# A change to a kernel

A Trainium2 kernel in Tile for eight cores. Each change is traced through the code before it is run; then its result is given, and at the end why.

## The inputs

From the reference program:

~~~python
D_MODEL = 1024
BATCH = 1
SEQ = 2048
DEPTH = 1
N_META = 16
BLK = 128
META_BLK = BLK
MLA_HEADS = 6
MLA_Q_RANK = 256
MLA_KV_RANK = 128
MLA_NOPE = 64
MLA_ROPE = 32
MLA_V = 64
ROPE_THETA = 10000.0
DIFF_HEADS = 4
DIFF_QK = 32
DIFF_V = 2 * DIFF_QK
SWA_HEADS = 6
SWA_KV_HEADS = 2
SWA_HD = 64
WINDOW = 128
REL_BUCKETS = 32
REL_MAX_DIST = 128
N_BIAS_HEADS = DIFF_HEADS + SWA_HEADS
D_FF = -(-(8 * D_MODEL) // (3 * 256)) * 256
NEG_INF = -1e30
IN_WIDTHS = (MLA_Q_RANK, MLA_KV_RANK, MLA_ROPE,
             DIFF_HEADS * 2 * DIFF_QK, DIFF_HEADS * 2 * DIFF_QK, DIFF_HEADS * DIFF_V,
             SWA_HEADS * SWA_HD, SWA_KV_HEADS * SWA_HD, SWA_KV_HEADS * SWA_HD)
D_IN = sum(IN_WIDTHS)
IN_OFFSETS = tuple(sum(IN_WIDTHS[:i + 1]) for i in range(len(IN_WIDTHS) - 1))
D_MIX = MLA_HEADS * MLA_V + DIFF_HEADS * DIFF_V + SWA_HEADS * SWA_HD
kernel_name = "hymba_mla_diff_swa_hybrid"
_drawn_inputs = setup_float32
def setup_float32(seed: int = 0) -> dict:
    key = jax.random.key(0)
    ks = jax.random.split(key, 20)
    n = jax.random.normal
    f32 = jnp.float32
    return {
        "x": n(ks[0], (BATCH, SEQ, D_MODEL), f32),
        "meta_tokens": n(ks[1], (N_META, D_MODEL), f32),
        "rel_bias": 0.5 * n(ks[2], (REL_BUCKETS, N_BIAS_HEADS), f32),
        "attn_norm": 1.0 + 0.02 * n(ks[3], (DEPTH, D_MODEL), f32),
        "w_in": n(ks[4], (DEPTH, D_MODEL, D_IN), f32) * D_MODEL ** -0.5,
        "mla_q_norm": 1.0 + 0.02 * n(ks[5], (DEPTH, MLA_Q_RANK), f32),
        "mla_w_qb": n(ks[6], (DEPTH, MLA_Q_RANK, MLA_HEADS * (MLA_NOPE + MLA_ROPE)), f32) * MLA_Q_RANK ** -0.5,
        "mla_kv_norm": 1.0 + 0.02 * n(ks[7], (DEPTH, MLA_KV_RANK), f32),
        "mla_w_kvb": n(ks[8], (DEPTH, MLA_KV_RANK, MLA_HEADS * (MLA_NOPE + MLA_V)), f32) * MLA_KV_RANK ** -0.5,
        "diff_lambda": 0.1 * n(ks[9], (DEPTH, 4, DIFF_QK), f32),
        "diff_subln": 1.0 + 0.02 * n(ks[10], (DEPTH, DIFF_V), f32),
        "swa_sinks": n(ks[11], (DEPTH, SWA_HEADS), f32),
        "w_out": n(ks[12], (DEPTH, D_MIX, D_MODEL), f32) * D_MIX ** -0.5,
        "ffn_norm": 1.0 + 0.02 * n(ks[13], (DEPTH, D_MODEL), f32),
        "w_gate": n(ks[14], (DEPTH, D_MODEL, D_FF), f32) * D_MODEL ** -0.5,
        "w_up": n(ks[15], (DEPTH, D_MODEL, D_FF), f32) * D_MODEL ** -0.5,
        "w_down": n(ks[16], (DEPTH, D_FF, D_MODEL), f32) * D_FF ** -0.5,
        "final_norm": 1.0 + 0.02 * n(ks[17], (D_MODEL,), f32),
    }
def setup_float32(seed=0):
    import zlib
    import numpy as np
    out = dict(_drawn_inputs(seed))
    spreads = {}
    factors = {'attn_norm': 3.677,
     'mla_q_norm': 8.0,
     'mla_kv_norm': 8.0,
     'diff_lambda': 5.975,
     'diff_subln': 27.655,
     'swa_sinks': 64.0,
     'ffn_norm': 11.41,
     'final_norm': 23.696}
    for name, (base, spread) in spreads.items():
        noise = np.random.default_rng([zlib.crc32(name.encode()), seed]).standard_normal(out[name].shape)
        drawn = base * np.exp(spread * noise) if base else spread * noise
        out[name] = __import__('jax').numpy.asarray(drawn.astype(out[name].dtype))
    for name, factor in factors.items():
        out[name] = (out[name] * factor).astype(out[name].dtype)
    return out
def setup_inputs():
    return {k: jnp.asarray(v).astype(jnp.bfloat16) for k, v in setup_float32(0).items()}
~~~

## The kernel

This version passes the check below. Parts that the changes do not touch are left out, as marked.

~~~python
import math
from contextlib import ExitStack
import numpy as np
import concourse.bass as bass
import concourse.tile as tile
from concourse import mybir
BF = mybir.dt.bfloat16
F16 = mybir.dt.float16
F32 = mybir.dt.float32
ALU = mybir.AluOpType
AF = mybir.ActivationFunctionType
AX = mybir.AxisListType
NM = 1040
L = 2080
B0 = NM - 15
NEG = -30000.0
GROUPS = [list(range(8))]
EPS = 1e-6
def input_shard_spec():
    return {}
def _bucket(n):
    n = np.maximum(n, 0)
    nf = np.maximum(n, 16).astype(np.float32)
    large = 16 + (np.log(nf / np.float32(16)) / np.float32(math.log(8.0)) * np.float32(16)).astype(np.int32)
    large = np.minimum(large, 31)
    return np.where(n < 16, n, large)
def _tables():
    oh = np.zeros((8, 34, L), np.float16)
    for c in range(8):
        n = NM - np.arange(L) + 16 * c
        b = _bucket(n)
        oh[c, b, np.arange(L)] = 1.0
        oh[c, 32] = n < 0
        oh[c, 33] = n >= 128
    inv = 10000.0 ** (-np.arange(0, 32, 2, dtype=np.float64) / 32)
    def rope(pos, scale):
        a = pos[..., None] * inv
        c, s = np.cos(a), np.sin(a)
        return np.concatenate([c, c, -s, s], -1) * scale
    rr = np.zeros((8, 128, 2, 2, 64), np.float32)
    q = np.arange(256)
    for c in range(8):
        g, i = 15 - q // 16, 15 - q % 16
        pos = 16 + 128 * g + 16 * c + i
        rr[c, :, 0] = rope(pos, 96 ** -0.5).reshape(2, 128, 64).transpose(1, 0, 2)
        rr[c, :, 1] = rope(16 + 256 * c + q, 1.0).reshape(2, 128, 64).transpose(1, 0, 2)
    rm = rope(np.arange(16), 1.0).astype(np.float32)
    return oh, rr, rm
def kernel(tc, ins, outs):
    nc = tc.nc
    V, S, P, PE, SY = nc.vector, nc.scalar, nc.gpsimd, nc.tensor, nc.sync
    out = outs[0]
# ... lines 53 to 64 left out
    tab = nc.dram_tensor("bias_tab", [17, L], F16)
    pid = SY.partition_id()
    def tabap(off, dims):
        return bass.AP(tensor=tab, offset=off, ap=dims)
    flip = [0]
    def ev(o, i, scale=None, eng=None):
        if eng is None:
            eng = flip[0] % 2
            flip[0] += 1
        if eng == 0:
            if scale is None:
                V.tensor_copy(o, i)
            else:
                V.tensor_scalar(o, i, scale, None, ALU.mult)
        else:
            if scale is None:
                S.copy(o, i)
            elif isinstance(scale, float):
                S.mul(o, i, scale)
            else:
                S.activation(o, i, AF.Copy, scale=scale)
    with ExitStack() as top:
        pp = top.enter_context(tc.psum_pool(name="ps", bufs=1))
        pers = top.enter_context(tc.sbuf_pool(name="pers", bufs=1))
        def st():
            return pp.tile([128, 512], F32, name="st", tag="st", bufs=3)
        def mx():
            return pp.tile([128, 512], F32, name="mx", tag="mx", bufs=2)
        def po():
            return pp.tile([128, 512], F32, name="po", tag="po", bufs=2)
        def ms():
            return pp.tile([128, 512], F32, name="ms", tag="ms", bufs=1)
        xq = pers.tile([128, 2, 1024], BF, name="xq")
        hsb = pers.tile([128, 2, 1024], F32, name="hsb")
        ids = pers.tile([128, 2, 128], F16, name="ids")
        yT = pers.tile([128, 8, 256], F16, name="yT")
        mhalf = pers.tile([128, 1], F32, name="mhalf")
        fg = pers.tile([128, 8], BF, name="fg")
        fgf = pers.tile([128, 8], F32, name="fgf")
        IDN, REV = ids[:, 0, :], ids[:, 1, :]
        ap_ = top.enter_context(tc.sbuf_pool(name="attn", bufs=1))
        win = ap_.tile([128, 8, 1408], BF, name="win", tag="KT")
        scr = ap_.tile([128, 11264], F16, name="scr", tag="VA")
# ... lines 108 to 115 left out
        KD = ap_.tile([65, 8, 4 * 256], F16, name="KD", tag="KD")
        SK = ap_.tile([65, 8, 2 * 256], F16, name="SK", tag="SK")
        VB = ap_.tile([128, 8, 2 * 576], F16, name="VB", tag="VB")
        KTm = ap_.tile([97, 6, 128], F16, name="KTm")
        KDm = ap_.tile([65, 4, 128], F16, name="KDm")
        SKm = ap_.tile([65, 2, 128], F16, name="SKm")
        Vm = ap_.tile([128, 2, 576], F16, name="Vm")
        QT = ap_.tile([97, 6, 256], F16, name="QT")
        QD = ap_.tile([65, 2, 4, 256], F16, name="QD", tag="QD")
        QB = ap_.tile([65, 4, 4, 128], F16, name="QB", tag="QB")
        QG = ap_.tile([65, 2, 16, 64], F16, name="QG")
        BT = ap_.tile([128, 11, 32], F16, name="BT")
        BTM = ap_.tile([128, 32], F16, name="BTM")
        BTD = ap_.tile([128, 4, 112], F16, name="BTD")
        MK = ap_.tile([128, 1024], F16, name="MK")
        DB = ap_.tile([128, 4, 640], F16, name="DB", tag="DB")
        SB = ap_.tile([128, 2, 2, 416], F16, name="SB")
        BTS = ap_.tile([128, 2, 2, 64], F16, name="BTS")
        BM = ap_.tile([128, 2, 2, 64], F16, name="BM")
        lam = ap_.tile([128, 1], F32, name="lam")
        subg = ap_.tile([128, 1], F32, name="subg")
        e2 = ap_.tile([128, 2], F16, name="e2")
        eb = ap_.tile([128, 2], BF, name="eb")
        NG = ap_.tile([128, 2, 2, 128], F16, name="NG")
        NGD = ap_.tile([128, 2, 4, 128], F16, name="NGD", tag="NGD")
        NGS = ap_.tile([128, 8, 128], F16, name="NGS")
        mid = ExitStack()
        pj = mid.enter_context(tc.sbuf_pool(name="proj", bufs=1))
        win2 = pj.tile([128, 8, 416], BF, name="win2")
        xTk = pj.tile([128, 8, 272], F16, name="xTk")
        xTq = pj.tile([128, 8, 256], F16, name="xTq")
        wkv = pj.tile([128, 768], BF, name="wkv")
        wqb = pj.tile([128, 2, 576], BF, name="wqb")
        rr = pj.tile([128, 2, 2, 64], F32, name="rr")
        rm = pj.tile([16, 64], F32, name="rm")
        Ks = pj.tile([96, 6, 256], F16, name="Ks")
        VsA = pj.tile([128, 2, 576], F16, name="VsA")
        gT = pj.tile([128, 8], BF, name="gT")
        gq = pj.tile([128, 2], BF, name="gq")
        gkv = pj.tile([128, 1], BF, name="gkv")
        wiv = ins["w_in"][0].rearrange("(k p) n -> p k n", p=128)
        x2 = ins["x"]
        for t in range(2):
            SY.dma_start(xk[:, t, :], bass.AP(tensor=x2, offset=pid * (256 * 1024) + t * 131072, ap=[[1024, 128], [1, 1024]]))
        SY.dma_start(oh, d_oh[bass.ds(pid, 1), :, :].rearrange("o p a -> p (o a)"))
        S.dma_start(ids[:], d_id[:, :, :])
        rb = pj.tile([32, 10], BF, name="rb")
        rb31 = pj.tile([32, 4], BF, name="rb31")
        S.dma_start(rb[:], ins["rel_bias"][:, :])
        S.dma_start(rb31[:], bass.AP(tensor=ins["rel_bias"], offset=310, ap=[[0, 32], [1, 4]]))
        wb = pj.tile([34, 17], F16, name="wb")
# ... lines 167 to 170 left out
        for t in range(2):
            SY.dma_start(xq[:, t, :], bass.AP(tensor=x2, offset=pid * (16 * 1024) + t * 8 * 131072, ap=[[128 * 1024, 8], [1024, 16], [1, 1024]]))
        SY.dma_start(win[:, :, 1152:1408], wiv[:, :, 1568:1824])
        SY.dma_start(win[:, :, 0:256], wiv[:, :, 416:672])
        SY.dma_start(win2[:], wiv[:, :, 0:416])
        SY.dma_start(win[:, :, 768:1152], wiv[:, :, 1184:1568])
        ssk = pj.tile([128, 3], F32, name="ssk")
        css = pj.tile([128, 3], F32, name="css")
        skb = pj.tile([128, 2], BF, name="skb")
# ... lines 180 to 211 left out
        def rstd_of(ss, n, width):
            V.tensor_scalar(ss, ss, 1.0 / width, EPS, ALU.mult, ALU.add)
            P.tensor_tensor(ss, ss, mhalf[0:n].broadcast_to(list(ss.shape)), ALU.pow)
        def sq_dve(junk_, src, acc):
            V.tensor_tensor_reduce(junk_, src, src, 1.0, 0.0, ALU.mult, ALU.add, acc)
        gTf = pj.tile([128, 8], F32, name="gTf")
        V.tensor_copy(gTf[:], gT[:])
        S.activation(xn_[0], xk[:, 0, :], AF.Square, accum_out=ssk[:, 0:1])
        sq_dve(xn_[1], xk[:, 1, :], ssk[:, 1:2])
        S.activation(xn_[2][0:16, :], xm, AF.Square, accum_out=ssk[0:16, 2:3])
        rstd_of(ssk[:], 128, 1024)
        V.tensor_scalar(xn_[0], xk[:, 0, :], ssk[:, 0:1], None, ALU.mult)
        V.tensor_scalar(xn_[1], xk[:, 1, :], ssk[:, 1:2], None, ALU.mult)
        S.activation(xn_[2][0:16, :], xm, AF.Copy, scale=ssk[0:16, 2:3])
        V.memset(NGS[:].rearrange("p a b -> p (a b)"), 0.0)
        for k in range(8):
            t_ = st() if k % 2 else mx()
            tv = t_[:].bitcast(F16)
            for t in range(2):
# ... lines 231 to 236 left out
        for r in range(5):
            t_ = st()
            PE.matmul(t_[64:81, 0:416], lhsT=wb[:], rhs=oh[:, r * 416:(r + 1) * 416], start=True, stop=True, tile_position=(0, 64))
            ev(tabs[:, r * 416:(r + 1) * 416], t_[64:81, 0:416])
# ... lines 241 to 252 left out
        SY.dma_start(gq[:], ins["mla_q_norm"][0].rearrange("(k p) -> p k", p=128))
        SY.dma_start(rr[:], d_rr[bass.ds(pid, 1), :, :, :, :].rearrange("o p a b c -> p (o a) b c"))
        SY.dma_start(rm[:], d_rm[:, :])
        SY.dma_start(wqb[:], ins["mla_w_qb"][0].rearrange("(k p) n -> p k n", p=128))
        toks = ((0, 128), (128, 256), (256, 272))
        for gr in range(2):
            t_ = st()
            for k in range(8):
                PE.matmul(t_[:, 0:272], lhsT=win[:, k, 256 + gr * 128:384 + gr * 128], rhs=xTk[:, k, :], start=k == 0, stop=k == 7)
            for hl in range(2):
                sl = slice(64 * hl, 64 * hl + 64)
                ev(KDs[:, 2 * gr + hl, :], t_[sl, 0:256], eng=gr)
                ev(KDm[0:64, 2 * gr + hl, 0:16], t_[sl, 256:272], eng=gr)
        def put_v(dst, src, n, eng):
            dst = dst.rearrange("p (r y e) -> p r y e", y=3, e=64)
            sv = src.rearrange("p (r y e) -> p r y e", y=2, e=64)
            for y in range(2):
                ev(dst[0:n, :, 2 * y, :], sv[:, :, y, :], eng=eng)
        for t, (a, b) in enumerate(toks):
            n = b - a
            t_ = st()
            for k in range(8):
                PE.matmul(t_[0:n, 0:256], lhsT=xTk[:, k, a:b], rhs=win[:, k, 512:768], start=k == 0, stop=k == 7)
            for k in range(8):
                PE.matmul(t_[0:n, 256:384], lhsT=xTk[:, k, a:b], rhs=win[:, k, 1280:1408], start=k == 0, stop=k == 7)
            put_v(VsB[:, t, :] if t < 2 else Vm[:, 1, :], t_[0:n, 0:384], n, (t + 1) % 2)
        t_ = st()
        for k in range(8):
            PE.matmul(t_[:, 0:272], lhsT=win[:, k, 1152:1280], rhs=xTk[:, k, :], start=k == 0, stop=k == 7)
        for G in range(2):
            ev(SKs[:, G, :], t_[64 * G:64 * G + 64, 0:256], eng=0)
            ev(SKm[0:64, G, 0:16], t_[64 * G:64 * G + 64, 256:272], eng=0)
        with tc.collective(replica_groups=GROUPS, shared_outs=[KD[0:64], SK[0:64], VB[:]], sems=3) as cc:
            s1, s2, s3 = cc.sems
            def bc_(cc, o, i, sem):
                return cc.remote_dma_broadcast_einops(o, i, remote_sem=sem, repeat="R p f -> S p R f")
            n1 = bc_(cc, KD[0:64], KDs.rearrange("p a b -> p (a b)"), s1)
            n3 = bc_(cc, VB[:], VsB.rearrange("p a b -> p (a b)"), s3)
            n2 = bc_(cc, SK[0:64], SKs.rearrange("p a b -> p (a b)"), s2)
            cc.wait_inc(s1, n1, acquire=[KD[0:64]])
            cc.wait_inc(s2, n2, acquire=[SK[0:64]])
            cc.wait_inc(s3, n3, acquire=[VB[:]])
        ssq = pj.tile([128, 2], F32, name="ssq")
        S.activation(xn_[0], xq[:, 0, :], AF.Square, accum_out=ssq[:, 0:1])
        sq_dve(xn_[1], xq[:, 1, :], ssq[:, 1:2])
        rstd_of(ssq[:], 128, 1024)
        V.tensor_scalar(xn_[0], xq[:, 0, :], ssq[:, 0:1], None, ALU.mult)
        S.activation(xn_[1], xq[:, 1, :], AF.Copy, scale=ssq[:, 1:2])
        for k in range(8):
            t_ = st() if k % 2 else mx()
            tv = t_[:].bitcast(F16)
            PE.transpose(tv[:, 0:128], xn_[1][:, k * 128:(k + 1) * 128], REV)
            PE.transpose(tv[:, 128:256], xn_[0][:, k * 128:(k + 1) * 128], REV)
            ev(xTq[:, k, :], tv[:, 0:256], gTf[:, k:k + 1])
        for gr in range(2):
            t_ = st()
            for k in range(8):
                PE.matmul(t_[:, 0:256], lhsT=win[:, k, gr * 128:gr * 128 + 128], rhs=xTq[:, k, :], start=k == 0, stop=k == 7)
            for hl in range(2):
                for c in range(2):
                    r0 = 64 * hl + 32 * c
                    ev(QB[32 * c:32 * c + 32, 2 * gr + hl, :, 64 * c:64 * c + 64], t_[r0:r0 + 32, 0:256].rearrange("p (u n) -> p u n", u=4), 32 ** -0.5, eng=gr)
        for c in range(2):
            for h in range(4):
# ... lines 317 to 319 left out
        for m in range(3):
            t_ = st()
            for k in range(8):
                PE.matmul(t_[:, 0:256], lhsT=win[:, k, 768 + m * 128:896 + m * 128], rhs=xTq[:, k, :], start=k == 0, stop=k == 7)
            for z in range(2):
                hh = 2 * m + z
                G, h = hh // 3, hh % 3
                ev(QG[0:64, G, :, h * 16:h * 16 + 16], t_[64 * z:64 * z + 64, 0:256].rearrange("p (g i) -> p g i", i=16), 0.125, eng=m % 2)
        dl = pj.tile([128, 4, 32], BF, name="dl")
        SY.dma_start(dl[:].rearrange("p a b -> p (a b)"), bass.AP(tensor=ins["diff_lambda"], offset=0, ap=[[0, 128], [1, 128]]))
        dl2 = pj.tile([128, 2, 32], F32, name="dl2")
        dls = pj.tile([128, 2], F32, name="dls")
        for z in range(2):
            V.tensor_tensor(dl2[:, z, :], dl[:, 2 * z, :], dl[:, 2 * z + 1, :], ALU.mult)
        V.tensor_reduce(dls[:], dl2[:], axis=AX.X, op=ALU.add)
        S.activation(dls[:], dls[:], AF.Exp)
        V.tensor_tensor(lam[:], dls[:, 0:1], dls[:, 1:2], ALU.subtract)
        V.tensor_scalar(lam[:], lam[:], 0.8 - 0.6, -1.0, ALU.add, ALU.mult)
        sgb = pj.tile([128, 1], BF, name="sgb")
        for z_ in range(2):
            SY.dma_start(sgb[64 * z_:64 * z_ + 64, :], ins["diff_subln"][0].rearrange("(p o) -> p o", o=1))
        V.tensor_scalar(subg[:], sgb[:], 1.0 - (0.8 - 0.6), None, ALU.mult)
        for kind in range(2):
            for z in range(2):
                special = kind == 1 and z == 1
                n_ = 384 if kind == 0 else 256
                o = B0 - 256 + 128 * z if kind == 0 else B0 - 128 + 128 * z
                for G in range(2):
                    r0 = 4 + 3 * G
                    dst = SB[64 * z:64 * z + 48, kind, G, :]
                    SY.dma_start(dst[:, 32:32 + n_], tabap(r0 * L + o, [[L, 3], [1, 16], [1, n_]]))
                    SY.dma_start(dst[:, 0:16], tabap((r0 + 7) * L + (B0 - 16 if special else B0 - 144), [[L, 3], [1, 16], [1, 16]]))
        for G in range(2):
            for z, o in ((0, B0 - 128), (1, B0)):
# ... lines 354 to 364 left out
        skr = pj.tile([1, 2, 48], BF, name="skr")
        SY.dma_start(skr[:].rearrange("p a (h i) -> p (a h) i", h=3), bass.AP(tensor=ins["swa_sinks"], offset=0, ap=[[6, 1], [1, 6], [0, 16]]))
        skf = pj.tile([1, 2, 48], F16, name="skf")
# ... lines 368 to 372 left out
        KT = ap_.tile([97, 8, 6 * 256], F16, name="KT", tag="KT")
        VA = ap_.tile([128, 8, 2 * 576], F16, name="VA", tag="VA")
        def mla_prep():
            SY.dma_start(KT[96:97].rearrange("p a b -> p (a b)"), d_one[:, :])
            gqf = pj.tile([128, 2], F32, name="gqf")
            V.tensor_copy(gqf[:], gq[:])
            gkvf = pj.tile([128, 1], F32, name="gkvf")
            V.tensor_copy(gkvf[:], gkv[:])
            junk = pj.tile([128, 256], F16, name="junk")
            cn = pj.tile([128, 3, 128], F16, name="cn")
            kr = pj.tile([128, 3, 32], F16, name="kr")
            r1 = pj.tile([128, 2, 32], F32, name="r1")
            r2 = pj.tile([128, 2, 32], F32, name="r2")
# ... lines 386 to 393 left out
            krf = pj.tile([128, 3, 32], F32, name="krf")
# ... lines 395 to 398 left out
            for t, (a, b) in enumerate(toks):
                n = b - a
                V.tensor_scalar(cn[0:n, t, :], ckr[0:n, t, 0:128], css[0:n, t:t + 1], None, ALU.mult)
            def rope(dst, src, tb, tmp1, tmp2):
                P.tensor_tensor(tmp1, src, tb(0, 32), ALU.mult)
                P.tensor_tensor(tmp2[..., 0:16], src[..., 16:32], tb(32, 48), ALU.mult)
                P.tensor_tensor(tmp2[..., 16:32], src[..., 0:16], tb(48, 64), ALU.mult)
                P.tensor_tensor(dst, tmp1, tmp2, ALU.add)
# ... lines 407 to 409 left out
            cT = pj.tile([128, 272], F16, name="cT")
# ... lines 411 to 433 left out
            with tc.collective(replica_groups=GROUPS, shared_outs=[KT[0:96], VA[:]], sems=2) as cc:
                s1, s2 = cc.sems
                n1 = bc_(cc, KT[0:96], Ks[:].rearrange("p a b -> p (a b)"), s1)
                n2 = bc_(cc, VA[:], VsA[:].rearrange("p a b -> p (a b)"), s2)
                cc.wait_inc(s1, n1, acquire=[KT[0:96]])
                cc.wait_inc(s2, n2, acquire=[VA[:]])
            yield
            cqn = pj.tile([128, 2, 256], F16, name="cqn")
            qss = pj.tile([128, 2], F32, name="qss")
# ... lines 443 to 453 left out
            cqT = pj.tile([128, 2, 256], F16, name="cqT")
# ... lines 455 to 461 left out
            qn = pj.tile([128, 2, 6, 96], F16, name="qn")
            q1 = pj.tile([128, 3, 32], F32, name="q1")
            q2 = pj.tile([128, 3, 32], F32, name="q2")
            for t in range(2):
                for hf in range(2):
# ... lines 467 to 471 left out
                    qrf = pj.tile([128, 3, 32], F32, name="qrf", tag="qrf", bufs=2)
# ... lines 473 to 485 left out
        def pt():
            return wk.tile([128, 512], F16, name="pt", tag="pt", bufs=6)
        jk = wk.tile([128, 512], F16, name="jk")
        def kblk(Kt, h, j):
            R, b = j // 2, j % 2
            return Kt[:, R, h * 256 + b * 128:h * 256 + b * 128 + 128]
        def vslot(Vt, slot):
            o = (slot // 2) * 192 + (slot % 2) * 64
            return slice(o, o + 128)
        def vblk(Vt, j, slot):
            R, b = j // 2, j % 2
            sl = vslot(Vt, slot)
            return Vt[:, R, b * 576 + sl.start:b * 576 + sl.stop]
        def grev(ap):
            return ap.rearrange("p (g i) -> p g i", i=16)[:, ::-1, :]
        BANKS = [[(-1, 0, False), (0, 256, True)],
# ... lines 502 to 505 left out
        def stream(Kt, Km, Q, h, Vt, vm, slot, O, oc, hd, first):
            pend = []
            def pv(p_, bank):
                for j, o, rv in bank:
                    w = 256 if j < 0 else 256 - 16 * j
                    m = p_[:, o:o + w]
                    sl = vslot(Vt, slot)
                    lt = Vm[:, vm, sl] if j < 0 else vblk(Vt, j, slot)
                    PE.matmul(O[:, oc:oc + w], lhsT=lt, rhs=grev(m) if rv else m, start=first and j < 0, stop=False, skip_group_check=True)
            for b, bank in enumerate(BANKS):
# ... lines 516 to 526 left out
                else:
                    if b == 0:
                        PE.matmul(s_[:, 240:288], lhsT=IDN, rhs=BTD[:, hd, 64:112], start=True, stop=False, skip_group_check=True)
                    else:
                        o = w1 - 32
                        for z in range(2):
                            n = 48 if (b == 1 and z == 0) else 32 if (b == 4 and z == 1) else 64
                            PE.matmul(s_[:, o + 240 * z:o + 240 * z + n], lhsT=IDN, rhs=BTD[:, hd, 0:n], start=z == 0, stop=False, skip_group_check=True)
                for j, o, rv in bank:
# ... lines 536 to 547 left out
        mm = wk.tile([128, 2, 6], F32, name="mm")
        def mla_pre():
            t_ = ms()
            for t in range(2):
                for h in range(6):
                    PE.matmul(t_[:, (t * 6 + h) * 16:(t * 6 + h) * 16 + 16], lhsT=QT[0:96, h, t * 128:t * 128 + 128], rhs=KTm[0:96, h, 0:16], start=True, stop=True)
            V.tensor_reduce(mm[:], t_[:, 0:192].rearrange("p (t h k) -> p t h k", t=2, h=6), axis=AX.X, op=ALU.max)
        def mla_max(h):
# ... lines 556 to 558 left out
            mp_ = wk.tile([128, 2, 5], F32, name="mp_", tag="mp_", bufs=3)
            P.memset(mp_[:].rearrange("p a b -> p (a b)"), -1e30)
            P.tensor_copy(mp_[:, :, 0:1], mm[:, :, h:h + 1])
            for t in range(2):
                for n in range(4 - 2 * t):
                    s_ = mx()
                    PE.matmul(s_[:], lhsT=QT[0:96, h, t * 128:t * 128 + 128], rhs=KT[0:96, 2 * n:2 * n + 2, h * 256:h * 256 + 256], start=True, stop=True)
                    lo = n - (2 - 2 * t)
                    if lo < 0:
                        V.tensor_reduce(mp_[:, t, n + 1:n + 2], s_[:], axis=AX.X, op=ALU.max)
                    else:
                        V.tensor_tensor_reduce(jk[:, 0:512], s_[:], MK[:, lo * 512:lo * 512 + 512], 1.0, -1e30, ALU.add, ALU.max, mp_[:, t, n + 1:n + 2])
                    yield
            ng = NG[:, h % 2]
# ... lines 573 to 579 left out
        def mla_out(h):
            if h % 2 == 0:
                open_o["m"] = po()
            O = open_o["m"]
            yield from stream(KT, KTm, QT[:, h, :], h, VA, 0, h, O, 256 * (h % 2), None, h % 2 == 0)
        def bcast_cols(r, bc, cols):
            P.tensor_copy(bc, cols.unsqueeze(len(cols.shape)).broadcast_to(list(cols.shape) + [64]))
        def mla_post(p):
            O = open_o["m"]
            nsb = wk.tile([128, 256], F32, name="nsb", tag="nsb", bufs=2)
            dsb = wk.tile([128, 256], F16, name="dsb", tag="dsb", bufs=2)
# ... lines 591 to 598 left out
            rc = wk.tile([128, 2, 2], F32, name="rc", tag="rc", bufs=2)
            V.reciprocal(rc[:].rearrange("p a b -> p (a b)"), c_[:, 0:4])
            bc = wk.tile([128, 2, 2, 64], F16, name="bc", tag="bc", bufs=2)
# ... lines 602 to 604 left out
            R = ms()
            for t in range(2):
                PE.matmul(R[:, t * 128:t * 128 + 128], lhsT=bc[:, t].rearrange("p a b -> p (a b)"), rhs=IDN, start=True, stop=True)
            V.tensor_tensor(yT[:, p, ::-1], nsb[:], R[:, 0:256], ALU.mult)
            yield
        md = wk.tile([128, 4, 4], F32, name="md")
        def diff_pre():
            t_ = ms()
            for h in range(4):
                for u in range(4):
                    PE.matmul(t_[:, (h * 4 + u) * 16:(h * 4 + u) * 16 + 16], lhsT=QB[:, h, 3 - u, :], rhs=KDm[:, h, 0:16], start=True, stop=True)
            mdv = t_[:, 0:256].rearrange("p (h u k) -> p h u k", h=4, u=4)
            V.tensor_tensor(mdv[:, :, 0, :], mdv[:, :, 0, :], DB[:, :, 112:128], ALU.add)
            V.tensor_reduce(md[:], mdv, axis=AX.X, op=ALU.max)
        def diff_max(h):
# ... lines 620 to 622 left out
            mp_ = wk.tile([128, 4, 6], F32, name="mpd", tag="mpd", bufs=3)
            P.memset(mp_[:].rearrange("p a b -> p (a b)"), -1e30)
            P.tensor_copy(mp_[:, :, 0:1], md[:, h, :].unsqueeze(2))
            for u in range(4):
                for n in range(u + 1):
                    s_ = mx()
                    PE.matmul(s_[:], lhsT=QB[:, h, 3 - u, :], rhs=KD[:, 2 * n:2 * n + 2, h * 256:h * 256 + 256], start=True, stop=n != u - 1, skip_group_check=True)
                    if n == u - 1:
                        PE.matmul(s_[:, 384:512], lhsT=IDN, rhs=DB[:, h, 0:128], start=False, stop=True, skip_group_check=True)
                    if n == u:
                        V.tensor_tensor_reduce(jk[:, 0:512], s_[:], DB[:, h, 128:640], 1.0, -1e30, ALU.add, ALU.max, mp_[:, u, n + 1:n + 2])
                    else:
                        V.tensor_reduce(mp_[:, u, n + 1:n + 2], s_[:], axis=AX.X, op=ALU.max)
# ... lines 636 to 643 left out
        def diff_out(h):
            O = po()
            open_o[h] = O
            for c in range(2):
                yield from stream(KD, KDm, QD[:, c, h, :], h, VB, 1, h, O, 256 * c, h, c == 0)
        def diff_evac(h, nsb, dsb):
            O = open_o[h]
            a, b = (0, 64) if h % 2 == 0 else (64, 0)
            S.copy(dsb[b:b + 64, :], O[b:b + 64, :])
            S.copy(nsb[a:a + 64, :], O[a:a + 64, :])
        dtl = {}
        def diff_post(h):
            if h % 2 == 0:
                nsb = wk.tile([128, 512], F32, name="nsd", tag="nsd", bufs=1)
                dsb = wk.tile([128, 512], F16, name="dsd", tag="dsd", bufs=1)
# ... lines 659 to 670 left out
            rc = wk.tile([128, 2, 2, 2], F32, name="rcd", tag="rcd", bufs=1)
            V.reciprocal(rc[:].rearrange("p a b c -> p (a b c)"), c_[:, 0:8])
            V.tensor_scalar(rc[:, :, 1, :], rc[:, :, 1, :], lam[:], None, ALU.mult)
            bc = wk.tile([128, 4, 2, 64], F16, name="bcd", tag="bcd", bufs=1)
            P.tensor_copy(bc[:], rc[:].rearrange("p a b c -> p (a b) c").unsqueeze(3).broadcast_to([128, 4, 2, 64]))
            yield
            yield
            R = ms()
# ... lines 679 to 681 left out
            tp_ = wk.tile([128, 2, 256], F32, name="tpd", tag="tpd", bufs=1)
            V.tensor_tensor(tp_[:].rearrange("p a b -> p (a b)"), nsb[:], R[:], ALU.mult)
            od = wk.tile([128, 256], F32, name="od", tag="od", bufs=1)
            P.tensor_tensor(od[:], tp_[:, 0, :], tp_[:, 1, :], ALU.add)
            sq = wk.tile([128, 256], BF, name="sqd", tag="sqd", bufs=1)
            S.activation(sq[:], od[:], AF.Square)
            yield
            yield
# ... lines 690 to 692 left out
            rs = wk.tile([128, 2, 2], F32, name="rsd", tag="rsd", bufs=1)
            V.tensor_scalar(rs[:].rearrange("p a b -> p (a b)"), c_[:, 0:4], EPS, None, ALU.add)
            P.tensor_tensor(rs[:].rearrange("p a b -> p (a b)"), rs[:].rearrange("p a b -> p (a b)"), mhalf[:].broadcast_to([128, 4]), ALU.pow)
            bc2 = wk.tile([128, 2, 2, 64], F16, name="bc2", tag="bc", bufs=2)
# ... lines 697 to 699 left out
            R = ms()
            for t in range(2):
                PE.matmul(R[:, t * 128:t * 128 + 128], lhsT=bc2[:, t].rearrange("p a b -> p (a b)"), rhs=IDN, start=True, stop=True)
            V.scalar_tensor_tensor(yT[:, 3 + p, ::-1], od[:], subg[:], R[:, 0:256], ALU.mult, ALU.mult)
            yield
        sw = {}
        def swa_tiles():
            sw["n"] = ap_.tile([128, 1024], F32, name="nsw", tag="QD")[:]
            t_ = ap_.tile([128, 2560], F16, name="pmds", tag="DB")
            sw["m"] = t_[:, 0:1024].rearrange("p (a b) -> p a b", a=2)
            sw["d"] = t_[:, 1024:2048]
            sw["s"] = ap_.tile([128, 16, 128], F16, name="PS", tag="QB")[:]
            sw["b"] = ap_.tile([128, 8, 2, 64], F16, name="bcs", tag="NGD")[:]
        def swa_max(G):
            msw = wk.tile([128, 8, 1], F32, name="msw", tag="msw", bufs=2)
            for tp in range(8):
                s_ = mx()
                lq = QG[:, G, 2 * tp:2 * tp + 2, :].rearrange("p a b -> p (a b)")
                kind = 1 if tp == 7 else 0
# ... lines 719 to 722 left out
                else:
                    PE.matmul(s_[:, 32:160], lhsT=lq, rhs=kblk(SK, G, b0), start=True, stop=True)
                    PE.matmul(s_[:, 160:416], lhsT=lq, rhs=SK[:, b0 // 2 + 1, G * 256:G * 256 + 256], start=True, stop=True)
                V.tensor_tensor_reduce(jk[:, 0:32 + n], s_[:, 0:32 + n], SB[:, kind, G, 0:32 + n], 1.0, -1e30, ALU.add, ALU.max, msw[:, tp, :])
                yield
            V.tensor_scalar(NGS[:, :, 64:65], msw[:], -1.0, None, ALU.mult)
            for hf in range(2):
                r_ = ms()
                for q in range(4):
                    PE.matmul(r_[:, q * 128:q * 128 + 128], lhsT=NGS[:, hf * 4 + q, :], rhs=IDN, start=True, stop=True)
                V.tensor_copy(QG[64:65, G, hf * 8:hf * 8 + 8, :], r_[64:65, :].rearrange("p (g n) -> p g n", g=8))
            yield
        def swa_out(G):
            O = [po(), po()]
            if G == 0:
                swa_tiles()
            PS, PM, nsw, dsw = sw["s"], sw["m"], sw["n"], sw["d"]
            sl = vslot(VB, 4 + G)
            for hf in range(2):
                s_ = st()
                n0 = 8 - hf
                PE.matmul(s_[:, 0:64 * n0], lhsT=IDN, rhs=BM[:, G, 0, :].unsqueeze(1).broadcast_to([128, n0, 64]), start=True, stop=False, skip_group_check=True)
                if hf:
                    PE.matmul(s_[:, 448:512], lhsT=IDN, rhs=BM[:, G, 1, :], start=False, stop=False, skip_group_check=True)
                PE.matmul(s_[:], lhsT=SKm[:, G, :], rhs=QG[:, G, hf * 8:hf * 8 + 8, :], start=False, stop=True, skip_group_check=True)
                S.activation(PM[:, hf, :], s_[:], AF.Exp)
                yield
            for jb in range(4):
                s_ = st()
                PE.matmul(s_[:], lhsT=IDN, rhs=BTS[:, G, :, :].rearrange("p a b -> p (a b)").unsqueeze(1).broadcast_to([128, 4, 128]), start=True, stop=False, skip_group_check=True)
                for q in range(4):
# ... lines 754 to 761 left out
                if jb == 0:
                    for hf in range(2):
                        PE.matmul(O[hf][:], lhsT=Vm[:, 1, sl], rhs=PM[:, hf, :], start=True, stop=False, skip_group_check=True)
                yield
            for j in range(16):
                gi = 15 - j
                lt = vblk(VB, j, 4 + G)
                for lo, hi in (((gi - 1, gi + 1),) if gi not in (0, 8) else ((7, 8), (8, 9)) if gi == 8 else ((0, 1),)):
                    PE.matmul(O[lo // 8][:, (lo % 8) * 64:(lo % 8) * 64 + 64 * (hi - lo)], lhsT=lt,
                              rhs=PS[:, j, 64 * (lo - gi + 1):64 * (hi - gi + 1)], start=False, stop=False, skip_group_check=True)
                if j % 4 == 3:
                    yield
            a, b = (0, 64) if G == 0 else (64, 0)
            for hf in range(2):
                ev(dsw[b:b + 64, hf * 512:hf * 512 + 512], O[hf][b:b + 64, :], eng=hf)
                ev(nsw[a:a + 64, hf * 512:hf * 512 + 512], O[hf][a:a + 64, :], eng=hf)
            yield
        def swa_post():
# ... lines 780 to 783 left out
            rc = wk.tile([128, 8, 2], F32, name="rcs")
            V.reciprocal(rc[:].rearrange("p a b -> p (a b)"), c_[:, 0:16])
            for hf in range(2):
                P.tensor_copy(bc[:, 4 * hf:4 * hf + 4], rc[:, 4 * hf:4 * hf + 4].unsqueeze(3).broadcast_to([128, 4, 2, 64]))
            yield
            for hf in range(2):
                R = ms() if hf == 0 else mx()
                for q in range(4):
                    PE.matmul(R[:, q * 128:q * 128 + 128], lhsT=bc[:, 4 * hf + q].rearrange("p a b -> p (a b)"), rhs=IDN, start=True, stop=True)
                rv = R[:].rearrange("p (g h i) -> p g h i", h=4, i=16)
                nv = nsw[:, hf * 512:hf * 512 + 512].rearrange("p (g h i) -> p g h i", h=4, i=16)
                for h in range(3):
                    yv = yT[:, 5 + h, 128 - 128 * hf:256 - 128 * hf].rearrange("p (g i) -> p g i", i=16)
                    V.tensor_tensor(yv[:, ::-1, ::-1], nv[:, :, h, :], rv[:, :, h, :], ALU.mult)
                yield
        units = [(diff_max(h), diff_out(h), diff_post, h) for h in range(4)]
# ... lines 800 to 805 left out
        wo = {}
        def load_gu(f2, tl):
            SY.dma_start(tl[:, 0], wgv[:, :, f2 * 256:f2 * 256 + 256])
            SY.dma_start(tl[:, 1], wuv[:, :, f2 * 256:f2 * 256 + 256])
            gu[f2] = tl
        def load_wout():
            wout = ap_.tile([128, 8, 1024], BF, name="wout", tag="KD")
            wo["w"] = wout
            for G in range(2):
                SY.dma_start(wout[64 * G:64 * G + 64, 5:8, :], ins["w_out"][0, 640 + 192 * G:832 + 192 * G].rearrange("(k p) n -> p k n", p=64))
            SY.dma_start(wout[:, 0:5, :], ins["w_out"][0, 0:640].rearrange("(k p) n -> p k n", p=128))
        def out_mm(t_, t, n, ks):
            for k in ks:
                PE.matmul(t_[:], lhsT=yT[:, k, t * 128:t * 128 + 128], rhs=wo["w"][:, k, n * 512:n * 512 + 512], start=k == ks[0], stop=k == ks[-1])
        def out_part():
            GU01 = ap_.tile([128, 2, 2, 8, 256], BF, name="GU01", tag="VB")
            for f2 in range(2):
                load_gu(f2, GU01[:, f2])
            GU2 = ap_.tile([128, 2, 8, 256], BF, name="GU2", tag="SK")
            load_gu(2, GU2[:])
            yield
            for t in range(2):
                for n in range(2):
                    t_ = st()
                    out_mm(t_, t, n, range(3, 8))
                    V.tensor_tensor(hsb[:, t, n * 512:n * 512 + 512], t_[:], xq[:, t, n * 512:n * 512 + 512], ALU.add)
                    yield
                    yield
        def step(g, n=1):
            for _ in range(n):
                try:
                    next(g)
                except StopIteration:
                    return False
            return True
        post = [None]
        def run_post(n):
            if post[0] is not None and not step(post[0], n):
                post[0] = None
        prep = mla_prep()
        part = out_part()
        for u in range(2):
            for _ in units[u][0]:
                step(prep)
        for u, (gm, go, pf, parg) in enumerate(units):
            nxt = units[u + 2][0] if u + 2 < len(units) else iter(())
            while step(go):
                step(nxt)
                step(prep)
                if u >= 8:
                    step(part)
                run_post(1)
            for _ in nxt:
                pass
            if u == 3:
                for _ in prep:
                    pass
            if u == 5:
                load_wout()
            if u == 10:
                for _ in part:
                    pass
            if post[0] is not None:
                for _ in post[0]:
                    pass
                post[0] = None
            if pf is not None and parg is not None:
                post[0] = pf(parg)
                run_post(1)
        if post[0] is not None:
            for _ in post[0]:
                pass
        mid.close()
        fp = top.enter_context(tc.sbuf_pool(name="ffn", bufs=1))
        hn = fp.tile([128, 2, 1024], F16, name="hn")
        hT = fp.tile([128, 8, 256], F16, name="hT")
        hss = fp.tile([128, 2], F32, name="hss")
        fin = fp.tile([128, 1024], BF, name="fin")
        act = fp.tile([128, 22, 256], BF, name="act")
        WD = [ap_.tile([128, 12, 1024], BF, name="WDA", tag="KT"), ap_.tile([128, 10, 1024], BF, name="WDB", tag="VA")]
        def wd(f):
            return WD[0][:, f, :] if f < 12 else WD[1][:, f - 12, :]
        def load_wd(f2):
            t_ = WD[0][:, 2 * f2:2 * f2 + 2, :] if f2 < 6 else WD[1][:, 2 * f2 - 12:2 * f2 - 10, :]
            SY.dma_start(t_, wdv[:, f2 * 2:f2 * 2 + 2, :])
        def load_ring(f2):
            tl = fp.tile([128, 2, 8, 256], BF, name="gur", tag="gur", bufs=3)
            load_gu(f2, tl[:])
        hs2 = fp.tile([128, 2, 2], F32, name="hs2")
        for t in range(2):
            for n in range(2):
                t_ = st() if n else mx()
                out_mm(t_, t, n, range(3))
                sl = slice(n * 512, n * 512 + 512)
                V.tensor_tensor(hsb[:, t, sl], t_[:], hsb[:, t, sl], ALU.add)
                S.activation(hn[:, t, sl], hsb[:, t, sl], AF.Square, accum_out=hs2[:, t, n:n + 1])
            V.tensor_tensor(hss[:, t:t + 1], hs2[:, t, 0:1], hs2[:, t, 1:2], ALU.add)
            rstd_of(hss[:, t:t + 1], 128, 1024)
            V.tensor_scalar(hn[:, t, :], hsb[:, t, :], hss[:, t:t + 1], None, ALU.mult)
            for k in range(8):
                t_ = mx() if k % 2 else ms()
                tv = t_[:].bitcast(F16)
                PE.transpose(tv[:, 0:128], hn[:, t, k * 128:k * 128 + 128], IDN)
                ev(hT[:, k, t * 128:t * 128 + 128], tv[:, 0:128], fgf[:, k:k + 1])
        for f2 in range(3, 6):
            load_ring(f2)
        for f2 in range(11):
            if f2 >= 2 and f2 + 4 < 11:
                load_ring(f2 + 4)
            load_wd(f2)
            g_ = gu[f2]
            for fz in range(2):
                f = f2 * 2 + fz
                t_ = mx()
                for z in range(2):
                    for k in range(8):
                        PE.matmul(t_[:, z * 256:z * 256 + 256], lhsT=g_[:, z, k, fz * 128:fz * 128 + 128], rhs=hT[:, k, :], start=k == 0, stop=k == 7)
                sg = fp.tile([128, 256], F32, name="sg", tag="sg", bufs=2)
                S.activation(sg[:], t_[:, 0:256], AF.Silu)
                V.tensor_tensor(act[:, f, :], sg[:], t_[:, 256:512], ALU.mult)
        SY.dma_start(fin[:], bass.AP(tensor=ins["final_norm"], offset=0, ap=[[0, 128], [1, 1024]]))
        osb = fp.tile([128, 2, 1024], BF, name="osb")
        fss = fp.tile([128, 2], F32, name="fss")
        ov = out[0].rearrange("(t g c i) d -> t c g i d", t=2, g=8, c=8)
        every = [ap_.tile([128, 8, 1024], BF, name="ev%d" % t, tag=("VB", "KD")[t]) for t in range(2)]
        for t in range(2):
            acc = [st(), st()] if t == 0 else [po(), po()]
            for f in range(22):
                for n in range(2):
                    PE.matmul(acc[n][:], lhsT=act[:, f, t * 128:t * 128 + 128], rhs=wd(f)[:, n * 512:n * 512 + 512], start=f == 0, stop=f == 21)
            for n in range(2):
                V.tensor_tensor(hsb[:, t, n * 512:n * 512 + 512], acc[n][:], hsb[:, t, n * 512:n * 512 + 512], ALU.add)
            S.activation(osb[:, t, :], hsb[:, t, :], AF.Square, accum_out=fss[:, t:t + 1])
            rstd_of(fss[:, t:t + 1], 128, 1024)
            V.scalar_tensor_tensor(osb[:, t, :], hsb[:, t, :], fss[:, t:t + 1], fin[:], ALU.mult, ALU.mult)
            with tc.collective(replica_groups=GROUPS, shared_outs=[every[t][:]], sems=1) as cc:
                (s1,) = cc.sems
                n1 = bc_(cc, every[t][:], osb[:, t, :], s1)
                cc.wait_inc(s1, n1, acquire=[every[t][:]])
            for c in range(8):
                (SY if c % 2 else S).dma_start(ov[t, c], every[t][:, c, :])
~~~

## The check

Each version is built for the chip and then run in the instruction-level simulator with its race detector on. The run must end, and the outputs must be finite and agree with the reference within bounds. A version can fail by a data race, a semaphore race, a deadlock, NaN or inf, wrong values, a read of memory that it has not written, or a refusal by the build. The simulator fills memory that was never written with NaN and refuses most reads of bytes that still belong to an earlier tile. Tile gives a tile its slot at its first write; tiles of one tag take their slots in the order in which the code first writes them, while other ready work may be reordered; a deadlock over slots is found when the kernel is built. The race detector takes semaphore waits and drains, with what follows from them, as order. Queue order serves between TensorE's matmuls and transposes, except in the row-tile case below; on another engine it does not order a compute instruction's write after an earlier compute instruction's read, whatever the distance. It also counts as data races, when nothing orders them, two engines on one PSUM bank and 32-partition quadrant, reads included; two matmuls from different row tiles of one tiling mode into one bank and quadrant; and two Pool instructions in which different Q7 cores both read or both write the same 16 partitions, the cores being counted from each operand's start partition. A wait on an engine's compute instruction covers its earlier compute instructions. Most reads of SBUF or PSUM bytes last written under another tensor's name are refused, padding included.

## Change 1, to the kernel above

~~~diff
--- before.py
+++ after.py
@@ -4,6 +4,8 @@
 import concourse.bass as bass
 import concourse.tile as tile
 from concourse import mybir
+from concourse.libnrt import PhysicalAddress
+from concourse.replica_groups import get_dma_mask_from_physical, logical_to_physical_core_id
 BF = mybir.dt.bfloat16
 F16 = mybir.dt.float16
 F32 = mybir.dt.float32
@@ -894,7 +896,7 @@
         hs2 = fp.tile([128, 2, 2], F32, name="hs2")
         for t in range(2):
             for n in range(2):
-                t_ = st() if n else mx()
+                t_ = st() if n else po()
                 out_mm(t_, t, n, range(3))
                 sl = slice(n * 512, n * 512 + 512)
                 V.tensor_tensor(hsb[:, t, sl], t_[:], hsb[:, t, sl], ALU.add)
@@ -902,6 +904,7 @@
             V.tensor_tensor(hss[:, t:t + 1], hs2[:, t, 0:1], hs2[:, t, 1:2], ALU.add)
             rstd_of(hss[:, t:t + 1], 128, 1024)
             V.tensor_scalar(hn[:, t, :], hsb[:, t, :], hss[:, t:t + 1], None, ALU.mult)
+        for t in range(2):
             for k in range(8):
                 t_ = mx() if k % 2 else ms()
                 tv = t_[:].bitcast(F16)
@@ -926,21 +929,51 @@
         SY.dma_start(fin[:], bass.AP(tensor=ins["final_norm"], offset=0, ap=[[0, 128], [1, 1024]]))
         osb = fp.tile([128, 2, 1024], BF, name="osb")
         fss = fp.tile([128, 2], F32, name="fss")
+        hf = fp.tile([128, 2, 1024], F32, name="hf")
+        PIECES = ((1024,), (512, 1024))
         ov = out[0].rearrange("(t g c i) d -> t c g i d", t=2, g=8, c=8)
         every = [ap_.tile([128, 8, 1024], BF, name="ev%d" % t, tag=("VB", "KD")[t]) for t in range(2)]
         for t in range(2):
+            for c in range(1, 8):
+                P.memset(every[t][:, c, 0:512], 0.0)
+                P.memset(every[t][:, c, 512:1024], 0.0)
+        def final(t):
             acc = [st(), st()] if t == 0 else [po(), po()]
-            for f in range(22):
-                for n in range(2):
+            f2 = fp.tile([128, 2], F32, name="f2", tag="f2", bufs=2)
+            for n in range(2):
+                sl = slice(n * 512, n * 512 + 512)
+                for f in range(22):
                     PE.matmul(acc[n][:], lhsT=act[:, f, t * 128:t * 128 + 128], rhs=wd(f)[:, n * 512:n * 512 + 512], start=f == 0, stop=f == 21)
-            for n in range(2):
-                V.tensor_tensor(hsb[:, t, n * 512:n * 512 + 512], acc[n][:], hsb[:, t, n * 512:n * 512 + 512], ALU.add)
-            S.activation(osb[:, t, :], hsb[:, t, :], AF.Square, accum_out=fss[:, t:t + 1])
+                V.tensor_tensor(hsb[:, t, sl], acc[n][:], hsb[:, t, sl], ALU.add)
+                S.activation(osb[:, t, sl], hsb[:, t, sl], AF.Square, accum_out=f2[:, n:n + 1])
+                if n == 0:
+                    P.tensor_tensor(hf[:, t, sl], hsb[:, t, sl], fin[:, sl], ALU.mult)
+            V.tensor_tensor(fss[:, t:t + 1], f2[:, 0:1], f2[:, 1:2], ALU.add)
             rstd_of(fss[:, t:t + 1], 128, 1024)
-            V.scalar_tensor_tensor(osb[:, t, :], hsb[:, t, :], fss[:, t:t + 1], fin[:], ALU.mult, ALU.mult)
-            with tc.collective(replica_groups=GROUPS, shared_outs=[every[t][:]], sems=1) as cc:
-                (s1,) = cc.sems
-                n1 = bc_(cc, every[t][:], osb[:, t, :], s1)
-                cc.wait_inc(s1, n1, acquire=[every[t][:]])
-            for c in range(8):
-                (SY if c % 2 else S).dma_start(ov[t, c], every[t][:, c, :])
+            S.activation(osb[:, t, 0:512], hf[:, t, 0:512], AF.Copy, scale=fss[:, t:t + 1])
+            V.scalar_tensor_tensor(osb[:, t, 512:1024], hsb[:, t, 512:1024], fss[:, t:t + 1], fin[:, 512:1024], ALU.mult, ALU.mult)
+        with tc.collective(replica_groups=GROUPS, shared_outs=[every[0][:], every[1][:]], sems=3) as cc:
+            for t in range(2):
+                final(t)
+                his = PIECES[t]
+                sems = cc.sems[t:t + len(his)]
+                for arm in tc.SwitchCoreId([mybir.EngineType.Pool], n=128):
+                    r = arm.logical % 8
+                    base = arm.logical - r
+                    home = logical_to_physical_core_id(base)
+                    dst = PhysicalAddress.from_phys(home)
+                    total = sum(bin(get_dma_mask_from_physical(logical_to_physical_core_id(base + q), home)).count("1") for q in range(1, 8))
+                    for q, hi in enumerate(his):
+                        lo = his[q - 1] if q else 0
+                        if r:
+                            cc.remote_dma(every[t][:, r, lo:hi], osb[:, t, lo:hi], remote_sem=sems[q], pid=dst.pnc, routing_id=dst.rid,
+                                          dma_engine_mask=get_dma_mask_from_physical(arm.pa.phys, home))
+                        else:
+                            if q == 0:
+                                cc.wait_entry_barrier(synchronizes=[every[t][:]])
+                            cc.wait_inc(sems[q], total, acquire=[every[t][:, :, lo:hi]])
+                for q, hi in enumerate(his):
+                    lo = his[q - 1] if q else 0
+                    for c in range(8):
+                        eng = P if t == 1 and c % 2 else SY
+                        eng.dma_start(ov[t, c][:, :, lo:hi], every[t][:, c, lo:hi] if c else osb[:, t, lo:hi])
~~~

### Trace

1. The diff, hunk by hunk.
 - Imports: `PhysicalAddress`, `get_dma_mask_from_physical`, `logical_to_physical_core_id`.
 - The last out-projection: `st() if n else po()` instead of `mx()`, so the PSUM tag is po (2 slots).
 - The transposes move into a second `for t in range(2)`; this touches hn, hT and tags mx and ms.
 - New tile `hf` [128,2,1024] F32; `PIECES`; 28 Pool memsets over `every[t][:, 1..7]` (slots VB and KD).
 - `final(t)`: matmuls run n-outer; per-half squares go to `f2`; a Pool product goes to `hf`; osb is written in two halves.
 - One collective with 3 semaphores replaces two with 1 each; `remote_dma` to the group's base core replaces the broadcast; the output DMAs read osb for c = 0 and `every` otherwise.

2. Out-projection in po. Trips: (t,n) = (0,0) po, (0,1) st, (1,0) po, (1,1) st. Does an earlier po tile still have a reader? The earlier po tiles belong to `mla_out`, `diff_out` and `swa_out`. Every unit and post generator is drained before `mid.close()`, so all their accesses are traced earlier. Two live tiles never share a bank, and the slot wait falls on reads that do not depend on the new tile. `out_mm` starts at `k == ks[0]` and stops at ks[-1] on its own bank. The accumulation is unchanged.

3. Split transpose loop. Pass 1 writes hn[:,0] and hn[:,1] in full, first as square junk and then through `V.tensor_scalar(hn[:, t, :], ...)`. Pass 2 reads `hn[:, t, k*128...]`. For t=0, k=0 the tile is ms, for k=1 it is mx, and for t=1, k=7 it is mx. Each bank has one transpose and one evacuation. The writer of every hn byte precedes its reader, and Tile's tracking adds the waits.

4. Space, in bytes per partition. The big slots are KT 24576, VA 22528, KD 16384, SK 8192, VB 18432, giving 90112. The remaining printed `attn` tiles make that about 129280, and `pers` adds 16992, giving 146272. The `ffn` pool: hn 4096, hT 4096, fin 2048, act 11264, gur 24576, sg 2048, osb 4096 and three small tiles at 32 each, giving 52320. With hf 8192 and f2 64 it is 60576. The total is 206848 against about 212,800 (about 208 KiB), leaving about 6,000. Lines 108 to 115 could hold another `attn` tile and wk's scope is not printed, so this is the printed sum only; it fits.

5. `every` slots. ev0 takes tag VB after VB and GU01; ev1 takes KD after KD and wout. The first writes are now Pool memsets, traced after the f2 loop that reads GU01 and after the last `out_mm` that reads wout. The writing order inside both tags is as before, so no slot cycle appears.

6. Uninitialised bytes. On core 3 nobody sends into `every`, yet its DMAs read `every[t][:, c, lo:hi]` for c = 1..7. The memsets cover columns 0:512 and 512:1024 for exactly c = 1..7, and c = 0 reads `osb[:, t, lo:hi]`. Plane 0 of `every` is written by nobody and read by nobody. No NaN can be read here.

7. `final(0)`: acc = two st banks. For n=0, f runs 0..21 into acc[0], then the add into hsb[:,0,0:512], the square into f2[:,0:1], and the Pool product. For n=1 acc[1] is handled likewise, without the product. f2 holds both columns before the sum, and `rstd_of` gives (mean+EPS)**mhalf as before. The low half is osb = (hsb*fin)*rstd; the high half is hsb*rstd*fin. That is the same function, with only rounding differing. `final(1)` uses two po banks, both distinct from the st pair.

8. Operand legality. The Pool product has SBUF operands only (hsb, fin, hf), which the Trainium skill's PSUM page demands of GpSimd. All of them start at partition 0, so each Q7 core touches its own 16 partitions. `S.activation(..., AF.Copy, scale=fss[...])` takes a [128,1] pointer scale, as `xn_[1]` did. ScalarE's square junk and VectorE's write to osb's high half overlap; Tile orders them as a write after a write.

9. Semaphore slices: t=0 gives `cc.sems[0:1]` and t=1 gives `cc.sems[1:3]`, three in all, matching `sems=3`. Each is used by one piece. Can early increments of one piece satisfy another's wait? Not with one semaphore per piece.

10. Counts. `total` sums, for q = 1..7, the bits of each sender's mask to home; the sender passes that same mask as `dma_engine_mask`. A wait for every engine of every sender is a full count. The Trainium skill's DMA page says only the full count shows landing, each participating engine posting +1. Whether a remote DMA posts one per masked bit is builder behaviour that is not printed. The generator's `q` does not leak over the loop's `q`.

11. Memset against remote write. On core 0, Pool zeroes `every[0][:,3,:]`; core 3 later writes the same bytes. What orders them? `every[0][:]` and `every[1][:]` are in `shared_outs` of a collective opened after all the memsets. The entry signal of a shared output follows its earlier accesses, the role it already had for slot reuse under KT and VB. The senders' wait lies inside `remote_dma`, whose body is not printed.

12. Landing to store. The root's `cc.wait_inc(sems[q], total, acquire=[every[t][:, :, lo:hi]])` names the bytes that the SP and Pool DMAs read next. For t=1 both pieces (0:512, 512:1024) are waited on in the arm before either set of DMAs is traced. The arms run on Pool, and Tile carries Pool's completion to SP.

13. Cycle. The root's Pool sits in the t=0 arm until seven senders deliver. A sender needs its own `final(0)` and the entry barrier. The barrier needs every core's entry, which precedes all the arms. No sender waits for the root's `final(1)`. After the t=0 arm the Pool goes on with hf and pow for t=1. The chain has no loop.

14. Values. On the root, plane r receives core r's osb, and `ov[t, c]` for c = r is the token block that plane had before. `ov[t, c][:, :, lo:hi]` is [8,16,n] against [128,n], the same pairing as the old full-width store. On other cores the output holds zeros in c = 1..7 and their own rows at c = 0. Does the check compare those? The check text speaks of outputs, not of per-core copies, and `input_shard_spec` is empty. Zeroing on non-roots keeps those copies finite, which fits a gather to the core whose output is taken. If every core's copy were compared, the result would be wrong values.

15. Weighing. No printed line gives a certain fault. The riskiest new access is the remote write over memset bytes on the root; `shared_outs` with the entry barrier closes it on arrival, and `wait_inc` with `acquire` closes the read after it. What stays open is whether non-root outputs are compared, and then the increment count per mask bit. The forecast is a pass, with wrong values as the chief alternative.

Verdict before the run: it passes the check (chance of passing: 70 in 100).

### Result

The version passed the check.

## Why change 1 passed

A near version read memory that it had not written, or went out of bounds:

~~~text
concourse.bass_interp.WorkerFailure: Worker process crashed during simulation: 3 (exit code 1), 4 (exit code 1)
Worker 3 raised RuntimeError: Attempt to read data for sbuf tensor ev0_2965 (id: 251) accessed memory that's potentially conflicting with
- GU01_2040 (line 823, id: 179)
(The other workers' errors are in this exception's `raised`, and on stderr.)
~~~

From that version to this one:

~~~diff
--- before.py
+++ after.py
@@ -930,35 +930,50 @@
         osb = fp.tile([128, 2, 1024], BF, name="osb")
         fss = fp.tile([128, 2], F32, name="fss")
+        hf = fp.tile([128, 2, 1024], F32, name="hf")
+        PIECES = ((1024,), (512, 1024))
         ov = out[0].rearrange("(t g c i) d -> t c g i d", t=2, g=8, c=8)
         every = [ap_.tile([128, 8, 1024], BF, name="ev%d" % t, tag=("VB", "KD")[t]) for t in range(2)]
+        for t in range(2):
+            for c in range(1, 8):
+                P.memset(every[t][:, c, 0:512], 0.0)
+                P.memset(every[t][:, c, 512:1024], 0.0)
         def final(t):
             acc = [st(), st()] if t == 0 else [po(), po()]
-            for f in range(22):
-                for n in range(2):
-                    PE.matmul(acc[n][:], lhsT=act[:, f, t * 128:t * 128 + 128], rhs=wd(f)[:, n * 512:n * 512 + 512], start=f == 0, stop=f == 21)
             f2 = fp.tile([128, 2], F32, name="f2", tag="f2", bufs=2)
             for n in range(2):
                 sl = slice(n * 512, n * 512 + 512)
+                for f in range(22):
+                    PE.matmul(acc[n][:], lhsT=act[:, f, t * 128:t * 128 + 128], rhs=wd(f)[:, n * 512:n * 512 + 512], start=f == 0, stop=f == 21)
                 V.tensor_tensor(hsb[:, t, sl], acc[n][:], hsb[:, t, sl], ALU.add)
                 S.activation(osb[:, t, sl], hsb[:, t, sl], AF.Square, accum_out=f2[:, n:n + 1])
+                if n == 0:
+                    P.tensor_tensor(hf[:, t, sl], hsb[:, t, sl], fin[:, sl], ALU.mult)
             V.tensor_tensor(fss[:, t:t + 1], f2[:, 0:1], f2[:, 1:2], ALU.add)
             rstd_of(fss[:, t:t + 1], 128, 1024)
-            V.scalar_tensor_tensor(osb[:, t, :], hsb[:, t, :], fss[:, t:t + 1], fin[:], ALU.mult, ALU.mult)
-        with tc.collective(replica_groups=GROUPS, shared_outs=[every[0][:], every[1][:]], sems=2) as cc:
+            S.activation(osb[:, t, 0:512], hf[:, t, 0:512], AF.Copy, scale=fss[:, t:t + 1])
+            V.scalar_tensor_tensor(osb[:, t, 512:1024], hsb[:, t, 512:1024], fss[:, t:t + 1], fin[:, 512:1024], ALU.mult, ALU.mult)
+        with tc.collective(replica_groups=GROUPS, shared_outs=[every[0][:], every[1][:]], sems=3) as cc:
             for t in range(2):
                 final(t)
-                sem = cc.sems[t]
+                his = PIECES[t]
+                sems = cc.sems[t:t + len(his)]
                 for arm in tc.SwitchCoreId([mybir.EngineType.Pool], n=128):
                     r = arm.logical % 8
                     base = arm.logical - r
                     home = logical_to_physical_core_id(base)
-                    if r:
-                        dst = PhysicalAddress.from_phys(home)
-                        cc.remote_dma(every[t][:, r, :], osb[:, t, :], remote_sem=sem, pid=dst.pnc, routing_id=dst.rid,
-                                      dma_engine_mask=get_dma_mask_from_physical(arm.pa.phys, home))
-                    else:
-                        cc.wait_entry_barrier(synchronizes=[every[t][:]])
-                        total = sum(bin(get_dma_mask_from_physical(logical_to_physical_core_id(base + q), home)).count("1") for q in range(1, 8))
-                        cc.wait_inc(sem, total, acquire=[every[t][:]])
-                for c in range(8):
-                    (SY if c % 2 else S).dma_start(ov[t, c], every[t][:, c, :] if c else osb[:, t, :])
+                    dst = PhysicalAddress.from_phys(home)
+                    total = sum(bin(get_dma_mask_from_physical(logical_to_physical_core_id(base + q), home)).count("1") for q in range(1, 8))
+                    for q, hi in enumerate(his):
+                        lo = his[q - 1] if q else 0
+                        if r:
+                            cc.remote_dma(every[t][:, r, lo:hi], osb[:, t, lo:hi], remote_sem=sems[q], pid=dst.pnc, routing_id=dst.rid,
+                                          dma_engine_mask=get_dma_mask_from_physical(arm.pa.phys, home))
+                        else:
+                            if q == 0:
+                                cc.wait_entry_barrier(synchronizes=[every[t][:]])
+                            cc.wait_inc(sems[q], total, acquire=[every[t][:, :, lo:hi]])
+                for q, hi in enumerate(his):
+                    lo = his[q - 1] if q else 0
+                    for c in range(8):
+                        eng = P if t == 1 and c % 2 else SY
+                        eng.dma_start(ov[t, c][:, :, lo:hi], every[t][:, c, lo:hi] if c else osb[:, t, lo:hi])
~~~

The easiest place to break is the store loop. Every core runs it, but only the core with `r == 0` receives planes 1 to 7. The others still read `every[t][:, c, lo:hi]` for c = 1..7.

In the near version nothing local wrote those planes on a non-root core. Worker 3 was refused: the read of `ev0` met bytes of `GU01`, the earlier tile of tag `VB`. Worker 4 also crashed, likely in the same way.

The differing lines that prevent this are `P.memset(every[t][:, c, 0:512], 0.0)` and its partner for `512:1024`, run over c = 1..7 for both t. They cover every plane that is read; plane 0 is replaced by `osb`. The rule is the check's: most reads of bytes last written under another tensor's name are refused.

On the root, the memsets are traced before the collective with both tiles in `shared_outs`. The later store waits because its bytes are in `acquire=[every[t][:, :, lo:hi]]`; `wait_inc` itself executes nothing by default, and the join pads the non-root arms. The three semaphores give each piece its own count. The pass does not settle a chip run.

The trace in hindsight. The forecast was right, and step 6 decided it: it paired the non-root reads with the memsets.

Step 13 is false where it says "The root's Pool sits in the t=0 arm until seven senders deliver". By default `wait_inc` executes nothing and holds no engine; later accesses to the acquired bytes wait.

Step 12 is false where it says "Tile carries Pool's completion to SP": the stores wait through `acquire`, not through a Pool completion. Its "are waited on in the arm" is false for the same reason: the arm only announces the two counts, and each store that reads `every` waits for the count of the bytes it reads.

The space sum recounts to 206848, with about 6,000 left, over the printed tiles only. Step 10's count per mask bit and step 11's ordering inside `remote_dma` rested on unprinted builder behaviour; the simulator accepted both. Step 14's doubt is settled for this check: zeros in non-root copies were not rejected.

To carry over. When a broadcast becomes a gather to one core but all cores still run the store, check for each core and plane who writes the bytes under the new tile's name before the read.
